# A change to a kernel

A Trainium2 kernel in raw Bass. Each change is traced through the code before it is run; then its result is given, and at the end why.

## The inputs

From the reference program:

~~~python
D_MODEL = 1024
BATCH = 1
SEQ = 256
DEPTH = 2
HEAD_DIM = 64
MIX_WIDTH = 768
MEM_HEADS = 4
MEM_WIDTH = MEM_HEADS * HEAD_DIM
N_MEM = 256
A_Q_HEADS = MIX_WIDTH // HEAD_DIM
A_KV_HEADS = 4
A_GROUP = A_Q_HEADS // A_KV_HEADS
WINDOW = 128
BLOCK = 128
B_HEADS = MIX_WIDTH // (2 * HEAD_DIM)
B_VDIM = 2 * HEAD_DIM
Q_BLOCK = 128
D_FF = 3584
N_EXPERTS = 8
TOP_K = 2
MOE_BLOCK = 128
EPS = 1e-6
NEG_INF = -1e30
N_EVEN = (DEPTH + 1) // 2
N_ODD = DEPTH // 2
A_QW = A_Q_HEADS * HEAD_DIM
A_KVW = A_KV_HEADS * HEAD_DIM
A_IN = A_QW + 2 * A_KVW + MEM_WIDTH
B_IN = 3 * MIX_WIDTH + MEM_WIDTH
OUT_IN = MIX_WIDTH + MEM_WIDTH
kernel_name = 'hybrid_swa_diffattn_memory_moe_encoder'
_drawn_inputs = setup_inputs
def setup_inputs(seed: int = 0) -> dict:
    key = jax.random.key(seed)
    ks = jax.random.split(key, 20)
    f32 = jnp.float32
    def w(k, shape, fan_in):
        return jax.random.normal(k, shape, f32) * fan_in ** -0.5
    x = jax.random.normal(ks[0], (BATCH, SEQ, D_MODEL), f32)
    mem = jax.random.normal(ks[1], (BATCH, N_MEM, D_MODEL), f32)
    norm_g = 1.0 + 0.05 * jax.random.normal(ks[2], (DEPTH, 4, D_MODEL), f32)
    mem_norm_g = 1.0 + 0.05 * jax.random.normal(ks[3], (D_MODEL,), f32)
    w_mem_kv = w(ks[4], (D_MODEL, 2 * MEM_WIDTH), D_MODEL)
    a_w_in = w(ks[5], (N_EVEN, D_MODEL, A_IN), D_MODEL)
    a_sink = 0.5 * jax.random.normal(ks[6], (N_EVEN, A_Q_HEADS), f32)
    a_w_out = w(ks[7], (N_EVEN, OUT_IN, D_MODEL), OUT_IN)
    b_w_in = w(ks[8], (N_ODD, D_MODEL, B_IN), D_MODEL)
    b_lambda = 0.1 * jax.random.normal(ks[9], (N_ODD, 4, HEAD_DIM), f32)
    b_subln_g = 1.0 + 0.05 * jax.random.normal(ks[10], (N_ODD, B_VDIM), f32)
    b_w_out = w(ks[11], (N_ODD, OUT_IN, D_MODEL), OUT_IN)
    ffn_w_gate = w(ks[12], (N_EVEN, D_MODEL, D_FF), D_MODEL)
    ffn_w_up = w(ks[13], (N_EVEN, D_MODEL, D_FF), D_MODEL)
    ffn_w_down = w(ks[14], (N_EVEN, D_FF, D_MODEL), D_FF)
    moe_w_router = w(ks[15], (N_ODD, D_MODEL, N_EXPERTS), D_MODEL)
    moe_w_gate = w(ks[16], (N_ODD, N_EXPERTS, D_MODEL, D_FF), D_MODEL)
    moe_w_up = w(ks[17], (N_ODD, N_EXPERTS, D_MODEL, D_FF), D_MODEL)
    moe_w_down = w(ks[18], (N_ODD, N_EXPERTS, D_FF, D_MODEL), D_FF)
    return {'x': x, 'mem': mem, 'norm_g': norm_g, 'mem_norm_g': mem_norm_g, 'w_mem_kv': w_mem_kv,
            'a_w_in': a_w_in, 'a_sink': a_sink, 'a_w_out': a_w_out,
            'b_w_in': b_w_in, 'b_lambda': b_lambda, 'b_subln_g': b_subln_g, 'b_w_out': b_w_out,
            'ffn_w_gate': ffn_w_gate, 'ffn_w_up': ffn_w_up, 'ffn_w_down': ffn_w_down,
            'moe_w_router': moe_w_router, 'moe_w_gate': moe_w_gate, 'moe_w_up': moe_w_up, 'moe_w_down': moe_w_down}
def setup_inputs(seed=0):
    import zlib
    import numpy as np
    out = dict(_drawn_inputs(seed))
    spreads = {}
    factors = {}
    for name, (base, spread) in spreads.items():
        noise = np.random.default_rng([zlib.crc32(name.encode()), seed]).standard_normal(out[name].shape)
        drawn = base * np.exp(spread * noise) if base else spread * noise
        out[name] = jnp.asarray(drawn.astype(out[name].dtype))
    for name, factor in factors.items():
        out[name] = (out[name] * factor).astype(out[name].dtype)
    return out
~~~

## The kernel

This version passes the check below. Parts that the changes do not touch are left out, as marked.

~~~python
import math
from contextlib import ExitStack
import concourse.bass as bass
from concourse import mybir
F32 = mybir.dt.float32
F32R = mybir.dt.float32r
I32 = mybir.dt.int32
ACT = mybir.ActivationFunctionType
ALU = mybir.AluOpType
AX = mybir.AxisListType.X
P = 128
D = 1024
T = 256
TT = T // P
KC = D // P
# ... lines 16 to 21 left out
WINDOW = 128
DFF = 3584
FCH = 512
NCH = DFF // FCH
FT = FCH // P
NE = 8
EPS = 1e-6
CAP = P
ROUNDS = T // CAP
LAMBDA_INIT = 0.8 - 0.6 * math.exp(-0.3)
# ... lines 32 to 38 stand in the diff
MOE_H = 2 * (B_SLAB + 7)
ROUND_H = 6 * NCH * NE
def slopes(n):
    return [2.0 ** (-8.0 * (i + 1) / n) for i in range(n)]
GROUPS = ([("A", h, 0) for h in range(A_HEADS)] + [("M", h, 0) for h in range(M_HEADS)]
          + [("B", h, c) for h in range(B_HEADS) for c in range(2)] + [("M", h, 0) for h in range(M_HEADS)])
PHASES = [(0, A_HEADS + M_HEADS), (A_HEADS + M_HEADS, len(GROUPS))]
ITEM_OF = {}
for _g, (_k, _h, _c) in enumerate(GROUPS):
    if _k != "B" or _c == 1:
# ... lines 49 to 64 left out
def build_encoder(nc, x, mem, norm_g, mem_norm_g, w_mem_kv, a_w_in, a_sink, a_w_out, b_w_in, b_lambda,
                  b_subln_g, b_w_out, ffn_gate, ffn_up, ffn_down, router, moe_gate, moe_up, moe_down, out):
    ctx = ExitStack()
    with ctx:
# ... lines 69 to 72 left out
        raw = sb("raw", [P, RAW_SLOTS, 4, 512])
        w_hi = sb("w_hi", [P, CUT_SLOTS, 4, 512], F32R)
        w_lo = sb("w_lo", [P, CUT_SLOTS, 4, 512], F32R)
        x_sb = sb("x_sb", [P, TT, D])
        tok = sb("tok", [P, TT, D])
        act_hi = sb("act_hi", [P, KC, T], F32R)
        act_lo = sb("act_lo", [P, KC, T], F32R)
        at_hi = sb("at_hi", [P, FT, T], F32R)
        at_lo = sb("at_lo", [P, FT, T], F32R)
        g_row = sb("g_row", [P, 2, D])
        ident = sb("ident", [P, P])
# ... lines 84 to 90 stand in the diff
        router_sb = sb("router_sb", [P, KC, NE])
        router2 = sb("router2", [P, KC, 2 * NE], F32R)
        cell = sb("cell", [P, 2])
        sink = sb("sink", [P, A_HEADS])
        sink8 = sb("sink8", [P, A_HEADS])
        sub_g = sb("sub_g", [P, 1])
        small = sb("small", [P, 48])
        per_group = sb("per_group", [P, 7, PR, TT])
        rt = sb("rt", [P, 16, TT * NE])
# ... lines 100 to 102 left out
        class Carve:
            def __init__(self):
                self.at = 0
            def __call__(self, *shape):
# ... lines 107 to 109 left out
                assert self.at <= ARENA
# ... lines 111 to 115 left out
        carve = Carve()
        qT = carve(6, T)
        kT = carve(6, T)
        vv = carve(TT, MIX)
        qmT = carve(2, T)
        s_buf = carve(2, TT, T)
        p_buf = carve(PR, TT, T)
        pT = carve(2, TT, T)
        o_raw = carve(6, T)
        sub_r = carve(T)[0:B_HEADS, :]
        sq = carve(2, T)
        lam_in = carve(4, HEAD)
        dist_w = carve(TT, T)
        dist = carve(TT, T)
        mkT = carve(2, T)
        mv = carve(TT, MEMW)
        junk = arena[:, 0:TT * D].rearrange("p (t d) -> p t d", t=TT)
        mem_sb = arena[:, 8192:8192 + TT * D].rearrange("p (t d) -> p t d", t=TT)
        carve = Carve()
# ... lines 135 to 144 stand in the diff
        ms = small[:, 2:4]
        root = small[:, 4:6]
        rstd = small[:, 6:8]
        mx, neg, den, e_sink, inv, tot, inv_l = (per_group[:, i, :, :] for i in range(7))
        lam_s = small[:, 32:34]
        lam_e = small[:, 34:36]
        neg_lam = small[:, 36:37]
        sub_gs = small[:, 37:38]
        over_f = small[:, 42:43]
# ... lines 154 to 158 left out
        bank = [ctx.enter_context(nc.psum_tensor(f"bank{i}", [P, 512], F32)) for i in range(8)]
        landed = [sem(f"landed{i}") for i in range(RAW_SLOTS)]
        early_in = [sem(f"early_in{i}") for i in range(EARLY)]
        cut_hi = sem("cut_hi")
        cut_lo = sem("cut_lo")
# ... lines 164 to 185 left out
        hid_turned, at_hi_done, at_done = sem("hid_turned"), sem("at_hi_done"), sem("at_done")
# ... lines 187 to 190 left out
        picked, gathered, xe_hi, xe_done = sem("picked"), sem("gathered"), sem("xe_hi"), sem("xe_done")
        ye_act, ye_dve = sem("ye_act"), sem("ye_dve")
        picked2, pick_ps, pick_T = sem("picked2"), sem("pick_ps"), sem("pick_T")
# ... lines 194 to 227 left out
        def raw_at(c, turns=0):
            if isinstance(turns, int) and MOE_H <= c + 6 * turns < MOE_H + EARLY:
                i = c + 6 * turns - MOE_H
                return early[:, i, :, :], early_in[i], 16
            if (c + 6 * turns if isinstance(turns, int) else c + 6) >= MOE_H + EARLY:
                c -= EARLY
            slot = c % RAW_SLOTS
            return raw[:, slot, :, :], landed[slot], 16 * (c // RAW_SLOTS + 1) + 16 * turns
        def spread_bank(i):
            return (bank[7], score_bank(len(GROUPS) - 3), score_bank(len(GROUPS) - 2))[i]
        LAST_BANKS = [(1, 3), (0, 2)]
        def turn_bank(k, c):
            return bank[(0 if k == B_N else 4) + c // 2]
        def score_bank(g):
            return bank[(2, 3, 6)[(g - PHASES[g >= PHASES[1][0]][0]) % 3]]
# ... lines 243 to 257 stand in the diff
                else:
                    dst = dst[:, :, 0:view]
                sp.dma_start(dst, src).then_inc(here, 16)
            def load_cols(h, c, w, c0, width):
# ... lines 262 to 272 stand in the diff
            def load_slab(s):
                w, c0, width, _ = slabs[s]
                load_cols(2 * s, 2 * s, w, c0, width)
            sp.dma_start(g_rows[0:8, :], mem_norm_g.rearrange("(c p) -> c p", p=P)).then_inc(gains_in, 16)
            for i in range(2):
                sp.dma_start(g_rows[8 + 16 * i:24 + 16 * i, :],
                             norm_g[i, 0:4:2, :].rearrange("a (c p) -> a c p", p=P)).then_inc(gains_in, 16)
            sp.dma_start(mem_sb, mem[0].rearrange("(t p) d -> p t d", p=P)).then_inc(mem_in, 16)
            load_slab(0)
            sp.dma_start(x_sb[:, :, :], x[0].rearrange("(t p) d -> p t d", p=P)).then_inc(x_in, 16)
            for s in range(1, 7):
                load_slab(s)
            load_chunk(FFN_H, FFN_H, ffn_gate[0], 0)
            load_chunk(FFN_H + 2, FFN_H + 2, ffn_up[0], 0)
            with sp.Fori(1, NCH) as j:
                c = FFN_H - 2
                load_chunk(c + 6 * j, c, ffn_gate[0], j)
                load_chunk(c + 6 * j + 2, c + 2, ffn_up[0], j)
                load_down(c + 6 * j + 4, c + 4, ffn_down[0], j - 1)
            load_down(FFN_H + 40, FFN_H + 40, ffn_down[0], NCH - 1)
            for s in B_PROJ + B_OUT:
# ... lines 294 to 315 stand in the diff
            with sp.If(over > CAP):
                load_experts(ROUND_H)
            for t in range(TT):
                sp.wait_ge(res_done, 7 + t)
                sp.dma_start(out[0, t * P:(t + 1) * P, :], x_sb[:, t, :]).then_inc(stored, 16)
            sp.wait_ge(stored, 16 * TT)
        @block.gpsimd
        def _(pool):
            pool.dma_start(lam_in[:, :, :], b_lambda[0].unsqueeze(0).broadcast_to([P, 4, HEAD])).then_inc(consts_in, 16)
# ... lines 325 to 329 left out
            nc.gpsimd.iota(slot_no[:, :], [[1, P]], base=0, channel_multiplier=0,
                           allow_small_or_imprecise_dtypes=True).then_inc(consts, 1)
            for t in range(TT):
                nc.gpsimd.iota(rev[:, t, :], [[-1, NE]], base=NE, channel_multiplier=0,
                               allow_small_or_imprecise_dtypes=True).then_inc(consts, 1)
            nc.gpsimd.iota(dist_w[:, :, :], [[P, TT], [-1, T]], base=0, channel_multiplier=1,
                           allow_small_or_imprecise_dtypes=True).then_inc(consts, 1)
            pool.wait_ge(pool_step, 2)
            nc.gpsimd.affine_select(out=ident[:, :], in_=ident[:, :], compare_op=ALU.not_equal, fill=1.0,
                                    base=0, pattern=[[-1, P]], channel_multiplier=1).then_inc(consts, 1)
            nc.gpsimd.affine_select(out=before[:, :], in_=ones[:, :], compare_op=ALU.is_gt, fill=0.0,
                                    base=0, pattern=[[1, P]], channel_multiplier=-1).then_inc(consts, 1)
# ... lines 342 to 346 left out
            def load_gain(r):
                if r >= 2:
                    pool.wait_ge(res_done, 2 * (r - 1))
                pool.dma_start(g_row[:, r % 2, :], row_gains[r].unsqueeze(0).broadcast_to([P, D])).then_inc(g_in[r % 2], 16)
# ... lines 351 to 372 left out
            for t in range(TT):
                nc.gpsimd.tensor_tensor(tok[:, t, :], tok[:, t, :], g_row[:, 1, :], ALU.mult).then_inc(rows_done, 1)
        @block.scalar
        def _(act):
            def cut(h, width=512):
                src, here, n = raw_at(h)
                ring = h % CUT_SLOTS
                act.wait_ge(here, n)
                if h >= CUT_SLOTS:
                    act.wait_ge(w_used, h - (CUT_SLOTS - 1))
                nc.scalar.activation(w_hi[:, ring, :, 0:width], src[:, :, 0:width],
                                     ACT.Copy).then_inc(cut_hi, 1)
            def cut_at(c, turns, width=512):
                src, here, n = raw_at(c, turns)
                ring = c % CUT_SLOTS
                act.wait_ge(here, n)
                act.wait_ge(w_used, c - (CUT_SLOTS - 1) + 6 * turns)
                nc.scalar.activation(w_hi[:, ring, :, 0:width], src[:, :, 0:width],
                                     ACT.Copy).then_inc(cut_hi, 1)
# ... lines 392 to 395 left out
            def cut_next(s):
                for h in (2 * s + 2, 2 * s + 3):
                    cut(h, width_of(h))
# ... lines 399 to 407 left out
            def squares_of(src, t):
                nc.scalar.activation(junk[:, t, :], src[:, t, :], ACT.Square,
# ... lines 410 to 414 left out
            def norm(src, tiles_done=None):
                for t in range(TT):
                    if tiles_done:
                        act.wait_ge(tiles_done[0], tiles_done[1] + t)
                    squares_of(src, t)
# ... lines 420 to 435 left out
            def exps(g):
# ... lines 437 to 444 left out
                for t in range(TT):
                    src = score_bank(g)[:, t * T:(t + 1) * T] if kind == "M" else s_buf[:, g % 2, t, :]
                    last = nc.scalar.activation(p_buf[:, b, t, :], src, ACT.Exp, bias=neg[:, b, t:t + 1],
# ... lines 448 to 457 left out
            def finish_block(v):
# ... lines 459 to 462 left out
                src = bank[4 + u % 2][:, 0:T]
                if GROUPS[GROUP_OF[v]][0] == "B":
# ... lines 465 to 467 left out
                    nc.scalar.activation(o_raw[:, h, :], src, ACT.Copy)
                    nc.scalar.activation(sq[:, h % 2, :], src, ACT.Square).then_inc(blk_hi, 1)
                else:
                    nc.scalar.activation(act_hi[:, u % 8, :], src, ACT.Copy).then_inc(blk_hi, 1)
# ... lines 472 to 492 left out
            def first_chunk(c, n, tiles):
                cut(c + 3)
                silu(n, tiles, c)
                cut(c + 4)
                cut(c + 5)
            def silu(n, tiles, h):
                act.wait_ge(w_used, h + 2)
                if not isinstance(n, int) or n >= 1:
                    act.wait_ge(hid_done, n)
                for t in range(tiles):
                    last = nc.scalar.activation(sil[:, t, :], bank[t][:, :], ACT.Silu)
                last.then_inc(silu_done, 1)
            def hidden_hi(n, tiles):
                act.wait_ge(hid_turned, n + 1)
                for t in range(tiles):
# ... lines 508 to 514 stand in the diff
                hidden_hi(n - 1, tiles)
                cut_at(c + 4, turns)
                cut_at(c + 5, turns)
# ... lines 518 to 524 stand in the diff
            norm(mem_sb)
            cut(0, width_of(0))
            act.wait_ge(g_turned, 2)
            turn_rows(0, MEM_N)
            cut(1, width_of(1))
            act.wait_ge(x_in, 16)
            norm(x_sb)
            cut_next(0)
            turn_rows(1, A_N, range(KC // 2))
            evacuate(0)
# ... lines 535 to 554 left out
            cut(FFN_H + 2)
            first_chunk(FFN_H, 0, TT)
            with act.Fori(1, NCH) as j:
                chunk(FFN_H - 2, j, j, TT)
            hidden_hi(NCH - 1, TT)
            load_table(ACT.Sqrt)
            cut(FFN_H + 42)
            act.wait_ge(y_added, 4 * NCH - 1)
            squares_of(y, 0)
            cut(FFN_H + 43)
            root_of(0, 1)
            act.wait_ge(y_added, 4 * NCH + 1)
# ... lines 567 to 590 left out
            cut(MOE_H + 2)
# ... lines 592 to 594 left out
            def gathered_hi(q):
                for i in range(2):
                    act.wait_ge(gathered, 2 * q + i + 1)
                    nc.scalar.activation(act_hi[:, 4 * i:4 * i + 4, 0:P],
                                         bank[1 + 2 * i][:, :].rearrange("p (c t) -> p c t", c=4),
                                         ACT.Copy).then_inc(xe_hi, 1)
            def expert_out(h):
                act.wait_ge(w_used, h + 1)
                nc.scalar.activation(y_e[:, 0:512], bank[4][:, :], ACT.Copy).then_inc(ye_act, 1)
            def copy_pickT(q):
                act.wait_ge(pick_ps, q + 1)
                nc.scalar.activation(pickT[:, :, :].rearrange("p a b -> p (a b)"), bank[7][:, 0:T],
                                     ACT.Copy).then_inc(pick_T, 1)
            def experts(r):
                c = MOE_H + r * ROUND_H
                n0 = NCH + r * NCH * NE
                q0 = r * NE
                gathered_hi(q0)
                first_chunk(c, n0, 1)
                c -= 2
                def rest(e):
                    if not isinstance(e, int) or e >= 1:
                        copy_pickT(q0 + e - 1)
                    chunk(c + 6, 7 * e, n0 + 7 * e + 1, 1)
                    with act.Fori(2, NCH - 1) as j:
# ... lines 620 to 626 stand in the diff
                    expert_out(c + 42 * e + 5)
                    rest(e)
                chunk(c, 7 * (NE - 1), n0 + 7 * (NE - 1), 1)
# ... lines 630 to 636 stand in the diff
            over = act.value_load(over_i[0:1, 0:1], min_val=0, max_val=T)
            with act.If(over > CAP):
                for h in range(3):
                    cut(MOE_H + ROUND_H + h)
                experts(1)
            load_table(ACT.Sqrt)
            act.wait_ge(y_final, 1)
            norm(y)
        @block.vector
        def _(dve):
# ... lines 647 to 652 left out
            def cut(c, turns=0, width=512):
                ring = c % CUT_SLOTS
                dve.wait_ge(cut_hi, c + 1 + 6 * turns)
                nc.vector.tensor_tensor(w_lo[:, ring, :, 0:width], raw_at(c, turns)[0][:, :, 0:width],
                                        w_hi[:, ring, :, 0:width].bitcast(F32), ALU.subtract).then_inc(cut_lo, 1)
            def width_of(h):
                return slabs[h // 2][2] if h // 2 in slabs else 512
            def cut_next(s):
                for h in (2 * s + 2, 2 * s + 3):
                    cut(h, 0, width_of(h))
# ... lines 663 to 670 left out
            def mean_of(t0, t1):
                nc.vector.tensor_scalar(ms[:, t0:t1], ss[:, t0:t1], 1.0 / D, EPS,
# ... lines 673 to 681 left out
            def norm_rows(src):
                for t in range(TT):
                    mean_of_squares(t)
                    inverse_of(t, t + 1)
                    nc.vector.tensor_scalar(tok[:, t, :], src[:, t, :], rstd[:, t:t + 1], None,
                                            ALU.mult).then_inc(normed, 1)
            def turn_rows(k, g, blocks=range(KC)):
                for c in blocks:
                    dve.wait_ge(act_hi_done, 8 * k + c - c % 2 + 2)
                    last = nc.vector.scalar_tensor_tensor(
                        out=act_lo[:, c, :], in0=turn_bank(k, c)[:, (c % 2) * T:(c % 2 + 1) * T],
                        scalar=g_col[:, 8 * g + c:8 * g + c + 1], in1=act_hi[:, c, :].bitcast(F32),
                        op0=ALU.mult, op1=ALU.subtract)
                    if c % 2 == 1:
                        last.then_inc(act_done, 1)
            def out_gains(s, i, r):
# ... lines 698 to 701 left out
                nc.vector.tensor_tensor(tok[:, 1, cols], bank[b + 1][:, :], g_row[:, r % 2, cols],
                                        ALU.mult).then_inc(evac_dve, 1)
                dve.wait_ge(evac_act, TURNS[s] + 1)
                chained(nc.vector.tensor_tensor(tok[:, 0, cols], bank[b][:, :], g_row[:, r % 2, cols], ALU.mult))
            def y_gains(r, t):
                dve.wait_ge(g_in[r % 2], 16 * (r // 2 + 1))
                chained(nc.vector.tensor_tensor(tok[:, t, :], y[:, t, :], g_row[:, r % 2, :], ALU.mult))
# ... lines 709 to 726 left out
            def max_of(g):
# ... lines 728 to 730 left out
                src = score_bank(g)[:, :].rearrange("p (t k) -> p t k", t=TT)
                if kind != "M":
                    slope = slopes(A_HEADS if kind == "A" else B_HEADS)[h]
                    d = dist_w if kind == "A" else dist
                    chained(nc.vector.scalar_tensor_tensor(
                        out=s_buf[:, g % 2, :, :], in0=d[:, :, :], scalar=-slope / SCALE, in1=src,
                        op0=ALU.mult, op1=ALU.add))
                    src = s_buf[:, g % 2, :, :]
                chained(nc.vector.reduce_max(mx[:, b, :], src, AX))
# ... lines 740 to 768 left out
            def finish_block(v):
# ... lines 770 to 774 left out
                else:
                    dve.wait_ge(blk_hi, u + 1)
                    nc.vector.tensor_tensor(act_lo[:, u % 8, :], bank[4 + u % 2][:, 0:T],
                                            act_hi[:, u % 8, :].bitcast(F32), ALU.subtract).then_inc(blk_done, 1)
            def second_cut(s):
                cut(2 * s + 3, 0, width_of(2 * s + 3))
# ... lines 781 to 806 left out
                                        ALU.mult).then_inc(sub_y, 1)
            def sub_los(i):
                dve.wait_ge(sub_hi, i + 1)
                dve.wait_ge(sub_y, i + 1)
                nc.vector.scalar_tensor_tensor(out=act_lo[:, 2 * i:2 * i + 2, :], in0=o_raw[:, 2 * i:2 * i + 2, :],
                                               scalar=sub_gs, in1=act_hi[:, 2 * i:2 * i + 2, :].bitcast(F32),
                                               op0=ALU.mult, op1=ALU.subtract).then_inc(sub_lo, 1)
            def hidden(n, tiles, h):
                dve.wait_ge(silu_done, n + 1)
                dve.wait_ge(w_used, h + 4)
                for t in range(tiles):
                    last = nc.vector.tensor_tensor(hid[:, t, :], bank[2 + t][:, :], sil[:, t, :], ALU.mult)
                last.then_inc(hid_done, 1)
            def hidden_lo(n, tiles):
                dve.wait_ge(at_hi_done, n + 1)
                for t in range(tiles):
                    last = nc.vector.tensor_tensor(at_lo[:, :, t * P:(t + 1) * P],
                                                   bank[6 + t][:, :].rearrange("p (f t) -> p f t", f=FT),
                                                   at_hi[:, :, t * P:(t + 1) * P].bitcast(F32), ALU.subtract)
                last.then_inc(at_done, 1)
            def add_down(m, h, tile_done=None):
                for i in range(4):
                    t, f = i // 2, i % 2
                    if i < 3:
                        dve.wait_ge(down_ps, 3 * m + i + 1)
                    else:
                        dve.wait_ge(w_used, h + 1)
                    dst = y[:, t, 512 * f:512 * f + 512]
                    dve.wait_ge(y_added, 4 * m + i + 1)
                    nc.vector.tensor_tensor(dst, bank[4 + f][:, :], dst, ALU.add).then_inc(y_added, 1)
                    if i == 1 and tile_done:
                        tile_done()
            def chunk(c, turns, n, tiles, after_turn=None, after_hidden=None, down=None, last_cut=True):
                cut(c + 2, turns)
                cut(c + 3, turns)
                hidden_lo(n - 1, tiles)
                if after_turn:
                    after_turn()
                cut(c + 4, turns)
                cut(c + 5, turns)
                hidden(n, tiles, c + 6 * turns)
                if after_hidden:
                    after_hidden()
                cut(c + 6, turns)
                if down is not None:
                    add_down(down, c + 5 + 6 * turns)
                if last_cut:
                    cut(c + 7, turns)
            def first_chunk(c, n, tiles):
                for i in range(3, 6):
                    cut(c + i)
                hidden(n, tiles, c)
# ... lines 859 to 864 left out
            cut(0)
            turn_rows(0, MEM_N)
            cut(1)
# ... lines 868 to 877 left out
            nc.vector.tensor_tensor(router2[:, :, NE:2 * NE], router_sb[:, :, :],
                                    router2[:, :, 0:NE].bitcast(F32), ALU.subtract).then_inc(act_step, 1)
# ... lines 880 to 891 left out
            chained(nc.vector.tensor_tensor(neg_lam, lam_e[:, 1:2], lam_e[:, 0:1], ALU.subtract))
            chained(nc.vector.tensor_scalar(neg_lam, neg_lam, -LAMBDA_INIT, None, ALU.add))
            def last_projection(s, g0):
                cut(2 * s + 2, 0, width_of(2 * s + 2))
# ... lines 896 to 907 left out
            cut(FFN_H + 2)
            first_chunk(FFN_H, 0, TT)
            with dve.Fori(1, NCH) as j:
                chunk(FFN_H - 2, j, j, TT, down=j - 1)
            hidden_lo(NCH - 1, TT)
            cut(FFN_H + 42)
            add_down(NCH - 1, FFN_H + 41, lambda: (dve.wait_ge(y_added, 4 * NCH - 1), y_gains(1, 0)))
            dve.wait_ge(y_added, 4 * NCH + 1)
            add_y(1)
            norm_rows(x_sb)
            cut(FFN_H + 43)
# ... lines 919 to 946 left out
            def top(src, best, eq, first, mask):
                chained(nc.vector.reduce_max(best, src, AX))
                chained(nc.vector.tensor_tensor(eq, src, per_expert(best), ALU.is_equal))
                chained(nc.vector.tensor_tensor(eq, eq, rev, ALU.mult))
                chained(nc.vector.reduce_max(first, eq, AX))
                chained(nc.vector.tensor_tensor(mask, eq, per_expert(first), ALU.is_equal))
# ... lines 953 to 956 left out
            nc.vector.tensor_tensor(m_d, m2, m1, ALU.subtract).then_inc(gap, 1)
# ... lines 958 to 967 left out
            def pick_rows(dst, e, done):
                for t in range(TT):
                    col = NE * t
                    last = nc.vector.tensor_scalar(dst[:, t, :], slot_no[:, :],
                                                   rt[:, 9, :][:, bass.ds(e + col, 1)],
                                                   rt[:, 8, :][:, bass.ds(e + col, 1)], ALU.is_equal, ALU.mult)
                last.then_inc(done, 1)
            def gathered_lo(q):
                for i in range(2):
                    dve.wait_ge(xe_hi, 2 * q + i + 1)
                    nc.vector.tensor_tensor(act_lo[:, 4 * i:4 * i + 4, 0:P],
                                            bank[1 + 2 * i][:, :].rearrange("p (c t) -> p c t", c=4),
                                            act_hi[:, 4 * i:4 * i + 4, 0:P].bitcast(F32),
                                            ALU.subtract).then_inc(xe_done, 1)
            def expert_out(h):
                dve.wait_ge(w_used, h + 1)
                nc.vector.tensor_copy(y_e[:, 512:1024], bank[5][:, :]).then_inc(ye_dve, 1)
# ... lines 985 to 993 left out
            def experts(r):
                c = MOE_H + r * ROUND_H
                n0 = NCH + r * NCH * NE
                q0 = r * NE
                gathered_lo(q0)
                first_chunk(c, n0, 1)
                c -= 2
                def rest(e):
                    prev = not isinstance(e, int) or e >= 1
                    q = q0 + e - 1
                    chunk(c + 6, 7 * e, n0 + 7 * e + 1, 1,
                          (lambda: add_scattered(q, e - 1, 0)) if prev else None,
                          (lambda: add_scattered(q, e - 1, 1)) if prev else None)
                    with dve.Fori(2, NCH - 1) as j:
# ... lines 1008 to 1014 stand in the diff
                    chunk(c, 7 * e, n0 + 7 * e, 1)
                    expert_out(c + 42 * e + 5)
                    pick_rows(pick2, e - 1, picked2)
                    rest(e)
                chunk(c, 7 * (NE - 1), n0 + 7 * (NE - 1), 1)
# ... lines 1020 to 1026 stand in the diff
                for t in range(TT):
                    add_scattered(q0 + NE - 1, NE - 1, t, LAST_BANKS[t])
                dve.wait_ge(y_acc, 2 * NE * (r + 1) + 1)
            pick_rows(pick, 0, picked)
            dve.wait_ge(pos_ps, 2)
            chained(nc.vector.tensor_copy(counts, bank[5][:, 0:NE]))
            chained(nc.vector.reduce_max(over_f, counts, AX))
            nc.vector.tensor_copy(over_i[:, :], over_f).then_inc(routed, 1)
            dve.wait_ge(routed, 1)
            cut(MOE_H + 2)
            over = dve.value_load(over_i[0:1, 0:1], min_val=0, max_val=T)
            experts(0)
            with dve.If(over > CAP):
                nc.vector.tensor_scalar(pos, pos, -float(CAP), None, ALU.add).then_inc(moved, 1)
                dve.wait_ge(moved, 1)
                for h in range(3):
                    cut(MOE_H + ROUND_H + h)
                pick_rows(pick, 0, picked)
# ... lines 1045 to 1049 left out
        def _(pe):
            def three(o, l_hi, l_lo, r_hi, r_lo, start, stop):
                nc.tensor.matmul(o, l_hi, r_hi, start=start, stop=False)
                nc.tensor.matmul(o, l_hi, r_lo, start=False, stop=False)
                return nc.tensor.matmul(o, l_lo, r_hi, start=False, stop=stop)
            def project(s, k_ready=None, between=None):
# ... lines 1056 to 1060 left out
                for i in range(2):
# ... lines 1062 to 1065 left out
                    pe.wait_ge(cut_lo, h + 1)
                    for b, job in enumerate(jobs):
                        for a in range(4):
                            k = 4 * i + a
                            o = bank[first_bank(s) + b]
                            if job[0] == "T":
                                c0 = job[1]
                                lh, ll = (m[:, ring, a, c0:c0 + P] for m in (w_hi, w_lo))
                                last = three(o[:, 0:T], lh, ll, act_hi[:, k, :], act_lo[:, k, :], k == 0, k == KC - 1)
                            else:
                                _, c0, w, t, _ = job
                                last = three(o[:, 0:w], act_hi[:, k, t * P:(t + 1) * P], act_lo[:, k, t * P:(t + 1) * P],
# ... lines 1078 to 1080 left out
                    if between and i == 0:
                        between()
# ... lines 1083 to 1183 left out
            def gate_or_up(h, c, first_bank, tiles, k_ready=None, rows_of=None):
                for i in range(2):
# ... lines 1186 to 1188 left out
                    if rows_of is not None:
                        pe.wait_ge(xe_done, 2 * rows_of + i + 1)
                    pe.wait_ge(cut_lo, h + i + 1)
                    for t in range(tiles):
                        for a in range(4):
                            k = 4 * i + a
                            last = three(bank[first_bank + t][:, :], act_hi[:, k, t * P:(t + 1) * P],
# ... lines 1196 to 1199 left out
            def turn_hidden(n, tiles):
                pe.wait_ge(hid_done, n + 1)
                for t in range(tiles):
                    for f in range(FT):
                        last = nc.tensor.transpose(bank[6 + t][:, f * P:(f + 1) * P], hid[:, t, f * P:(f + 1) * P],
                                                   ident[:, :])
                last.then_inc(hid_turned, 1)
            def dense_down(h, c, n):
                pe.wait_ge(at_done, n + 1)
                pe.wait_ge(cut_lo, h + 2)
                for i in range(4):
                    t, f = i // 2, i % 2
                    pe.wait_ge(y_added, 4 * n + max(i, 1))
                    for a in range(FT):
                        ring = (c + a // 2) % CUT_SLOTS
                        col = (a % 2) * D + 512 * f
                        r_hi, r_lo = (m[:, ring, :, :].rearrange("p a n -> p (a n)")[:, col:col + 512]
                                      for m in (w_hi, w_lo))
                        last = three(bank[4 + f][:, :], at_hi[:, a, t * P:(t + 1) * P], at_lo[:, a, t * P:(t + 1) * P],
                                     r_hi, r_lo, a == 0, a == FT - 1)
                        if i == 3 and a % 2 == 1:
# ... lines 1221 to 1227 stand in the diff
                    pe.wait_ge(cut_lo, h + i + 1)
                    for a in range(2):
                        for f in range(2):
                            col = a * D + 512 * f
                            r_hi, r_lo = (m[:, ring, :, :].rearrange("p a n -> p (a n)")[:, col:col + 512]
                                          for m in (w_hi, w_lo))
# ... lines 1234 to 1240 stand in the diff
            pe.wait_ge(g_turned, 2)
            turn_rows(0)
            project(0, 0, lambda: (pe.wait_ge(act_done, 4), turn_rows(1)))
            pe.wait_ge(act_done, 8)
            for s in A_PROJ[:-1]:
                project(s)
            project(A_PROJ[-1], None, lambda: first_scores(0))
            pe.wait_ge(evac_act, TURNS[A_PROJ[-1]] + 1)
            pe.wait_ge(evac_dve, TURNS[A_PROJ[-1]] + 1)
# ... lines 1250 to 1256 left out
            with pe.Fori(1, NCH) as j:
# ... lines 1258 to 1260 left out
                turn_hidden(j - 1, TT)
                gate_or_up(c + 6 * j + 2, c + 2, 2, TT)
                dense_down(c + 6 * j + 4, c + 4, j - 1)
            turn_hidden(NCH - 1, TT)
            dense_down(FFN_H + 40, FFN_H + 40, NCH - 1)
# ... lines 1266 to 1297 left out
            def gather(q):
                pe.wait_ge(picked, q + 1)
                for k in range(KC):
                    for t in range(TT):
                        last = nc.tensor.matmul(bank[1 + 2 * (k // 4)][:, (k % 4) * P:(k % 4 + 1) * P],
                                                tok[:, t, k * P:(k + 1) * P], pick[:, t, :],
# ... lines 1304 to 1306 left out
            def turn_pick(q):
                pe.wait_ge(picked2, q + 1)
                for t in range(TT):
                    last = nc.tensor.transpose(bank[7][:, t * P:(t + 1) * P], pick2[:, t, :], ident[:, :])
                last.then_inc(pick_ps, 1)
            def scatter(q, t, banks=(1, 3)):
# ... lines 1313 to 1318 left out
                for f in range(2):
                    last = nc.tensor.matmul(bank[banks[f]][:, :], pickT[:, t, :], y_e[:, 512 * f:512 * f + 512],
                                            start=True, stop=True)
                last.then_inc(scattered, 1)
            def experts(r):
                c = MOE_H + r * ROUND_H
                n0 = NCH + r * NCH * NE
                q0 = r * NE
                if r >= 1:
                    pe.wait_ge(y_acc, 2 * q0 + 1)
                gather(q0)
                pe.wait_ge(silu_done, n0)
# ... lines 1331 to 1337 stand in the diff
                    if mid:
                        mid()
# ... lines 1340 to 1346 stand in the diff
                    if prev:
                        turn_pick(q)
                    chunk(c + 42 * e + 6, n0 + 7 * e + 1, True, False,
                          (lambda: scatter(q, 0)) if prev else None,
                          (lambda: scatter(q, 1)) if prev else None)
                    with pe.Fori(2, NCH - 1) as j:
                        chunk(c + 42 * e + 6 * j, n0 + 7 * e + j)
                    last = isinstance(e, int) and e == NE - 1
                    def next_rows():
# ... lines 1356 to 1362 stand in the diff
                    rest(e)
# ... lines 1364 to 1371 stand in the diff
            experts(0)
            pe.wait_ge(routed, 1)
            over = pe.value_load(over_i[0:1, 0:1], min_val=0, max_val=T)
            with pe.If(over > CAP):
                experts(1)
_INS = ['x', 'mem', 'norm_g', 'mem_norm_g', 'w_mem_kv', 'a_w_in', 'a_sink', 'a_w_out', 'b_w_in', 'b_lambda',
        'b_subln_g', 'b_w_out', 'ffn_w_gate', 'ffn_w_up', 'ffn_w_down', 'moe_w_router', 'moe_w_gate', 'moe_w_up',
        'moe_w_down']
_OUTS = [((1, T, D), 'float32')]
def kernel(**inputs):
# ... lines 1382 to 1397 left out
~~~

## The check

Each version is built for the chip and then run in the instruction-level simulator with its race detector on. The run must end, and the outputs must be finite and agree with the reference within bounds. A version can fail by a data race, a semaphore race, a deadlock, NaN or inf, wrong values, a read of memory that it has not written, or a refusal by the build. The simulator fills memory that was never written with NaN and refuses most reads of bytes that still belong to an earlier tile. The race detector takes semaphore waits and drains, with what follows from them, as order. Queue order serves between TensorE's matmuls and transposes, except in the row-tile case below; on another engine it does not order a compute instruction's write after an earlier compute instruction's read, whatever the distance. It also counts as data races, when nothing orders them, two engines on one PSUM bank and 32-partition quadrant, reads included; two matmuls from different row tiles of one tiling mode into one bank and quadrant; and two Pool instructions in which different Q7 cores both read or both write the same 16 partitions, the cores being counted from each operand's start partition. A wait on an engine's compute instruction covers its earlier compute instructions. Most reads of SBUF or PSUM bytes last written under another tensor's name are refused, padding included.

## Change 1, to the kernel above

~~~diff
--- before.py
+++ after.py
@@ -32,7 +32,7 @@
 FAR = 1e32
 SCALE = HEAD ** -0.5
 RAW_SLOTS = 6
-EARLY = 4
+EARLY = 5
 CUT_SLOTS = 3
 FFN_H = 14
 B_SLAB = 7 + 3 * NCH
@@ -84,7 +84,7 @@
         ones = sb("ones", [P, P])
         before = sb("before", [P, P])
         slot_no = sb("slot_no", [P, P])
-        ARENA = 14080
+        ARENA = 14336
         arena = sb("arena", [P, ARENA])
         g_rows = sb("g_rows", [40, P])
         g_col = sb("g_col", [P, 40])
@@ -135,10 +135,10 @@
         hid = carve(TT, FCH)
         sil = carve(TT, FCH)
         y = carve(TT, D)
-        y_e = carve(D)
-        pick = carve(TT, P)
-        pick2 = carve(TT, P)
-        pickT = carve(TT, P)
+        pick = hid[:, 1, 0:TT * P].rearrange("p (t c) -> p t c", t=TT)
+        pick2 = hid[:, 1, TT * P:2 * TT * P].rearrange("p (t c) -> p t c", t=TT)
+        pickT = sil[:, 1, 0:TT * P].rearrange("p (t c) -> p t c", t=TT)
+        y_e = g_row[:, 1, :]
         early = carve(EARLY, 4, 512)
         ss = small[:, 0:2]
         ss4 = small[:, 44:48].rearrange("p (a b) -> p a b", a=2)
@@ -243,15 +243,16 @@
         block = ctx.enter_context(nc.Block())
         @block.sync
         def _(sp):
-            def load(h, c, src, view=None, moe=None):
-                if moe == "early":
+            def load(h, c, src, view=None, moe=False):
+                if moe and isinstance(h, int) and h < MOE_H + EARLY:
                     i = h - MOE_H
                     sp.wait_ge(sub_lo, B_HEADS // 2)
                     dst, here = early[:, i, :, :], early_in[i]
                 else:
                     slot = (c - (EARLY if moe else 0)) % RAW_SLOTS
                     if not isinstance(h, int) or h >= RAW_SLOTS:
-                        sp.wait_ge(cut_lo, h - (RAW_SLOTS - 1) - (EARLY if moe == "first" else 0))
+                        first = moe and isinstance(h, int) and h < MOE_H + EARLY + RAW_SLOTS
+                        sp.wait_ge(cut_lo, h - (RAW_SLOTS - 1) - (EARLY if first else 0))
                     dst, here = raw[:, slot, :, :], landed[slot]
                 if view is None:
                     dst = dst.rearrange("p a n -> p (a n)").rearrange("p (q n) -> p q n", q=2)
@@ -262,11 +263,11 @@
                 v = w.rearrange("(k p) f -> p k f", p=P)
                 for i in range(2):
                     load(h + i, c + i, v[:, 4 * i:4 * i + 4, c0:c0 + width], width)
-            def load_chunk(h, c, w, j, moe=None):
+            def load_chunk(h, c, w, j, moe=False):
                 v = w.rearrange("(k p) (j f) -> j p k f", p=P, f=FCH)[j]
                 for i in range(2):
                     load(h + i, c + i, v[:, 4 * i:4 * i + 4, :], FCH, moe)
-            def load_down(h, c, w, j, moe=None):
+            def load_down(h, c, w, j, moe=False):
                 v = w.rearrange("(j q p) n -> j p q n", q=FT, p=P)[j]
                 for i in range(2):
                     load(h + i, c + i, v[:, 2 * i:2 * i + 2, :], None, moe)
@@ -294,22 +295,22 @@
                 load_slab(s)
             def load_experts(base):
                 c = MOE_H + base
-                start = "later" if base else "early"
-                load_chunk(c, c, moe_gate[0, 0], 0, start)
-                load_chunk(c + 2, c + 2, moe_up[0, 0], 0, start)
+                load_chunk(c, c, moe_gate[0, 0], 0, True)
+                load_chunk(c + 2, c + 2, moe_up[0, 0], 0, True)
                 c -= 2
-                def chunk(h, e, j, e_down, j_down, moe="later"):
-                    load_chunk(h, c, moe_gate[0, e], j, moe)
-                    load_chunk(h + 2, c + 2, moe_up[0, e], j, moe)
-                    load_down(h + 4, c + 4, moe_down[0, e_down], j_down, moe)
-                chunk(c + 6, 0, 1, 0, 0, "later" if base else "first")
-                with sp.Fori(2, NCH) as j:
+                def chunk(h, e, j, e_down, j_down):
+                    load_chunk(h, c, moe_gate[0, e], j, True)
+                    load_chunk(h + 2, c + 2, moe_up[0, e], j, True)
+                    load_down(h + 4, c + 4, moe_down[0, e_down], j_down, True)
+                for j in (1, 2):
+                    chunk(c + 6 * j, 0, j, 0, j - 1)
+                with sp.Fori(3, NCH) as j:
                     chunk(c + 6 * j, 0, j, 0, j - 1)
                 with sp.Fori(1, NE) as e:
                     chunk(c + 42 * e, e, 0, e - 1, NCH - 1)
                     with sp.Fori(1, NCH) as j:
                         chunk(c + 42 * e + 6 * j, e, j, e, j - 1)
-                load_down(c + ROUND_H, c + ROUND_H, moe_down[0, NE - 1], NCH - 1, "later")
+                load_down(c + ROUND_H, c + ROUND_H, moe_down[0, NE - 1], NCH - 1, True)
             load_experts(0)
             sp.wait_ge(routed, 1)
             over = sp.value_load(over_i[0:1, 0:1], min_val=0, max_val=T)
@@ -508,7 +509,7 @@
                     last = nc.scalar.activation(at_hi[:, :, t * P:(t + 1) * P],
                                                 bank[6 + t][:, :].rearrange("p (f t) -> p f t", f=FT), ACT.Copy)
                 last.then_inc(at_hi_done, 1)
-            def chunk(c, turns, n, tiles, extra=None):
+            def chunk(c, turns, n, tiles, extra=None, last_cut=True):
                 cut_at(c + 2, turns)
                 cut_at(c + 3, turns)
                 silu(n, tiles, c + 6 * turns)
@@ -518,7 +519,8 @@
                 if extra:
                     extra()
                 cut_at(c + 6, turns)
-                cut_at(c + 7, turns)
+                if last_cut:
+                    cut_at(c + 7, turns)
             act.wait_ge(cell_set, 1)
             load_table(ACT.Sqrt)
             act.wait_ge(mem_in, 16)
@@ -620,7 +622,8 @@
                         chunk(c, 7 * e + j, n0 + 7 * e + j, 1)
                     last = isinstance(e, int) and e == NE - 1
                     chunk(c + 36, 7 * e, n0 + 7 * e + 6, 1,
-                          None if last else (lambda: gathered_hi(q0 + e + 1)))
+                          (lambda: copy_pickT(q0 + e)) if last else (lambda: gathered_hi(q0 + e + 1)),
+                          last_cut=not last)
                 rest(0)
                 with act.Fori(1, NE - 1) as e:
                     chunk(c, 7 * e, n0 + 7 * e, 1)
@@ -630,7 +633,7 @@
                 expert_out(c + 42 * (NE - 1) + 5)
                 rest(NE - 1)
                 hidden_hi(n0 + NE * NCH - 1, 1)
-                copy_pickT(q0 + NE - 1)
+                cut(c + ROUND_H + 1)
                 expert_out(c + ROUND_H + 1)
             experts(0)
             act.wait_ge(routed, 1)
@@ -1008,7 +1011,7 @@
                         chunk(c, 7 * e + j, n0 + 7 * e + j, 1)
                     last = isinstance(e, int) and e == NE - 1
                     chunk(c + 36, 7 * e, n0 + 7 * e + 6, 1,
-                          None if last else (lambda: pick_rows(pick, e + 1, picked)),
+                          (lambda: pick_rows(pick2, e, picked2)) if last else (lambda: pick_rows(pick, e + 1, picked)),
                           None if last else (lambda: gathered_lo(q0 + e + 1)), last_cut=not last)
                 rest(0)
                 with dve.Fori(1, NE - 1) as e:
@@ -1020,7 +1023,6 @@
                 expert_out(c + 42 * (NE - 1) + 5)
                 pick_rows(pick2, NE - 2, picked2)
                 rest(NE - 1)
-                pick_rows(pick2, NE - 1, picked2)
                 hidden_lo(n0 + NE * NCH - 1, 1)
                 cut(c + ROUND_H + 1)
                 expert_out(c + ROUND_H + 1)
@@ -1221,7 +1223,7 @@
                             last.then_inc(w_used, 1)
                     if i < 3:
                         last.then_inc(down_ps, 1)
-            def expert_down(h, c, n, first, last_chunk):
+            def expert_down(h, c, n, first, last_chunk, between=None):
                 pe.wait_ge(at_done, n + 1)
                 for i in range(2):
                     ring = (c + i) % CUT_SLOTS
@@ -1234,7 +1236,8 @@
                             last = three(bank[4 + f][:, :], at_hi[:, 2 * i + a, 0:P], at_lo[:, 2 * i + a, 0:P],
                                          r_hi, r_lo, first and i == 0 and a == 0, last_chunk and i == 1 and a == 1)
                     last.then_inc(w_used, 1)
-                return last
+                    if between and i == 0:
+                        between()
             pe.wait_ge(consts, 6)
             pe.wait_ge(gains_in, 16 * 3)
             nc.tensor.transpose(bank[0][:, 0:40], g_rows[:, :], ident[0:40, 0:40]).then_inc(g_turned, 1)
@@ -1331,7 +1334,7 @@
                 gate_or_up(c, c, 0, 1, rows_of=q0)
                 gate_or_up(c + 2, c + 2, 2, 1)
                 c -= 2
-                def chunk(h, n, first=False, last=False, mid=None, late=None, rows_of=None):
+                def chunk(h, n, first=False, last=False, mid=None, late=None, rows_of=None, in_down=None):
                     pe.wait_ge(silu_done, n)
                     gate_or_up(h, c, 0, 1, rows_of=rows_of)
                     turn_hidden(n - 1, 1)
@@ -1340,7 +1343,7 @@
                     gate_or_up(h + 2, c + 2, 2, 1)
                     if late:
                         late()
-                    expert_down(h + 4, c + 4, n - 1, first, last)
+                    expert_down(h + 4, c + 4, n - 1, first, last, in_down)
                 def rest(e):
                     prev = not isinstance(e, int) or e >= 1
                     q = q0 + e - 1
@@ -1356,7 +1359,11 @@
                         if prev:
                             pe.wait_ge(y_acc, 2 * q + 3)
                         gather(q0 + e + 1)
-                    chunk(c + 42 * e + 36, n0 + 7 * e + 6, late=None if last else next_rows)
+                    if last:
+                        chunk(c + 42 * e + 36, n0 + 7 * e + 6, late=lambda: turn_pick(q0 + e),
+                              in_down=lambda: turn_hidden(n0 + 7 * e + 6, 1))
+                    else:
+                        chunk(c + 42 * e + 36, n0 + 7 * e + 6, late=next_rows)
                 rest(0)
                 with pe.Fori(1, NE - 1) as e:
                     chunk(c + 42 * e, n0 + 7 * e, last=True, rows_of=q0 + e)
@@ -1364,8 +1371,6 @@
                 e = NE - 1
                 chunk(c + 42 * e, n0 + 7 * e, last=True, rows_of=q0 + e)
                 rest(e)
-                turn_hidden(n0 + NE * NCH - 1, 1)
-                turn_pick(q0 + NE - 1)
                 expert_down(c + ROUND_H, c + ROUND_H, n0 + NE * NCH - 1, False, True)
                 for t in range(TT):
                     scatter(q0 + NE - 1, t, LAST_BANKS[t])
~~~

### Trace

1. The hunks in order.
 - EARLY goes 4 to 5 and ARENA 14080 to 14336.
 - `pick`, `pick2` become views of `hid[:, 1]`, `pickT` of `sil[:, 1]`, `y_e` of `g_row[:, 1, :]`; `early` moves down in the arena.
 - `load` decides "early" and "first" from `h`; `load_chunk`/`load_down` take a boolean; `load_experts` unrolls j = 1, 2.
 - ACT `chunk` gains `last_cut`; the last chunk does `copy_pickT` as its extra, and a later `cut(c + ROUND_H + 1)` replaces the old `copy_pickT`.
 - DVE does the last `pick_rows(pick2, ...)` inside the last chunk.
 - PE `expert_down` gains `between`, `chunk` gains `in_down`; the last `turn_pick` moves before the down projection and the last `turn_hidden` into its middle (bank 6, `hid_turned`, `at_hi`, `at_lo`).

2. Arena sum in fp32 columns: hid 1024, sil 1024, y 2048, so `early` starts at 4096; 5 x 2048 = 10240 gives 14336, equal to ARENA. Named SBUF tensors: raw 48 KiB, w_hi and w_lo 48, x_sb and tok 16, act 16, at 8, g_row 8, four [P, P] 2, arena 56: 202 KiB or 206848 bytes. The printed small ones add about 3 KB, so about 209.8 KB against about 208 KiB (about 212,800 bytes). Some allocation lines are left out, so the sum cannot be finished, but growth is only 1 KiB and the printed part fits.

3. Does `early` now overwrite live bytes? New bytes are 4096 to 5888 and 14080 to 14336. In the attention layout vv is 3072-4608, qmT 4608-5120, s_buf 5120-6144. The old range already held mv and slot 1's tail of s_buf. PE reads vv and qmT before the last memory-head product that reads mv, and the same `sp.wait_ge(sub_lo, B_HEADS // 2)` protects mv; group 27 uses slot 1 of s_buf, after group 26 in slot 0. The wait that frees the later reads covers the earlier ones on each engine. Closed as far as the printed lines go.

4. Slots. MOE_H = 2 * (28 + 7) = 70, so h = 70..74 are early. Loader, j = 1: h = 74 with `early[:, 4]`; h = 75 has c = 69, slot (69 - 5) % 6 = 4; `raw_at(75)` gives 70 % 6 = 4. The slot's prior user is h = 64, and the wait is 75 - 5 - 5 = 65. At h = 80 (j = 2) the wait is 70, prior user 69. At h = 81, no longer first, the wait is 76, prior user 75. The loop from j = 3 starts at h = 86 with wait 81, prior user 80. Symbolic turns: c = 70 gives 76 >= 75, so EARLY is subtracted; slot 65 % 6 = 5, landed 16 * 11 + 16 * turns, matching h = 70 + 6 * turns. Round two starts at 406, and 401 % 6 = 5 continues. Closed.

5. The aliased buffers. The experts call `silu` and `hidden` with tiles = 1, touching only `hid[:, 0]` and `sil[:, 0]`. `junk` covers arena 0-2048, thus all three pick buffers, but the norm's squares precede routing, and the final `norm(y)` waits `y_final`, after the scatters. `y_e` in `g_row[:, 1, :]`: the last printed reader is Pool's `tok` multiply with `rows_done`; the gather must read that tok, though PE's wait on it is in left-out lines. ACT and DVE write `y_e` after `w_used` from PE work that follows the gather. All are F32 views, legal for PE, ACT and DVE.

6. The last chunk, r = 0, e = 7, c = 68: h = 398, n = n0 + 55. DVE: cuts 400 and 401, `hidden_lo(n - 1)`, `pick_rows(pick2, 7, picked2)`, cuts 402 and 403, `hidden`, cut 404. picked2 reaches 8 (six in the loop, one for NE - 2, this one), which `turn_pick(7)` awaits. pick2's earlier reader, `turn_pick(6)`, precedes the scatters that DVE already added. ACT: cuts 400, 401, silu, `hidden_hi(n - 1)`, cuts 402, 403, `copy_pickT(7)` needing pick_ps 8, cut 404.

7. Deadlock? PE's up weights need cut_lo 401 and 402, done before pick_rows. `expert_down` i = 0 needs cut_lo 403; ACT's cut 402 needs w_used 400. `turn_hidden(n0 + 55)` needs hid_done n0 + 56; DVE's `hidden` needs silu_done and `w_used` 402, met by the up projection. Cut 404 needs w_used 402. The deferred 405 = c + 337 needs w_used 403, met by down i = 0. No cycle appears.

8. Bank 6 at the moved `turn_hidden`: its previous readers, `hidden_hi(n - 1)` and `hidden_lo(n - 1)`, are before at_done n0 + 55, for which `expert_down` waits. The transpose into bank 6 is therefore ordered, and the accumulation in banks 4 and 5 is not disturbed.

9. Is `at_hi` still being read when the moved transpose signals? PE order in `expert_down(402, ..., n0 + 54)`: i = 0 reads `at_hi[:, 2 * i + a, 0:P]` for blocks 0 and 1; then `if between and i == 0: between()` runs `turn_hidden(n0 + 55, 1)` and raises hid_turned to n0 + 56; then i = 1 reads blocks 2 and 3 of `at_hi` and `at_lo`, still the hidden values of n0 + 54.
 ACT, after cut 404, skips 405 and runs `hidden_hi(n0 + 55, 1)`: `act.wait_ge(hid_turned, n + 1)`, then writes `at_hi[:, :, t * P:(t + 1) * P]`, all four blocks of the same columns 0:128.

10. Does another wait hold ACT until i = 1 has read? ACT's strongest `w_used` wait before it is 402, from `cut_at(404)`. Down i = 1 raises w_used to 404. `cut(405)` stands after `hidden_hi` and needs only 403. `copy_pickT` waits pick_ps, raised before the down projection. hid_turned covers PE work up to the transpose only; the Trainium skill's TensorE page has matmuls complete in program order, so i = 1's twelve matmuls follow the signal. In the old code the transpose stood after the whole `expert_down`, so its signal also covered these reads. Ordinary chunks keep that order: `turn_hidden(n - 1)` comes after the preceding down projection.

11. The second half follows: `hidden_lo(n0 + 55, 1)` on DVE waits at_hi_done from ACT and writes all of `at_lo[:, :, 0:128]`, also unordered with i = 1's reads of `at_lo`. Its `cut(404)` waits only cut_hi. There is one buffer for each of at_hi and at_lo, with no alternate half for tiles = 1.

12. Forecast: loads, aliases and semaphore counts close, but the last transpose releases ACT to overwrite `at_hi` while PE's second half of the previous down projection may still read it. This missing order exists on every run of round 0, and the detector should report the SBUF race. Wrong values would depend on timing and rank below it.

Verdict before the run: it fails with a data race (chance of passing: 4 in 100).

### Result

The version failed with a data race.

~~~text
RaceCondition: Single-core race (core 0)
WRITE(at_hi) without proper synchronization with prior op READ(at_hi) which is PE instruction #6805, but this WRITE is only synchronized with PE instructions through #6800.
Prior Instruction I-7235 :  PE Matmult out=[dt.float32@bank5_set:[[512, 128], [1, 512]]] in=[dt.float32r@w_lo_set+2560:[[6144, 128], [1, 512]], dt.float32r@at_hi_set+512:[[1024, 128], [1, 128]]] start_tensor_calc=False stop_tensor_calc=False tile_size=(128, 128) tile_position=(0, 0) 
Current Instruction I-1722 : ACT Activation wait:S[hid_turned]>=63 out=[dt.float32r@at_hi_set:[[1024, 128], [256, 4], [1, 128]]] in=[dt.float32@bank6_set:[[512, 128], [1, 512]], 0, 1, 0] func=ActivationFunctionType.Copy  update:S[at_hi_done]++1
~~~

## Trying a fix

Steps 9 and 10 found it: #6800 fits the moved transpose, which raises `hid_turned` to 63; #6805 is the second half's block 2 read, `at_hi_set+512`. The last `hidden_hi` needs a wait on that half, whose final matmul raises `w_used` to 404, `c + ROUND_H`.

~~~diff
--- before.py
+++ after.py
@@ -633,4 +633,5 @@
                 expert_out(c + 42 * (NE - 1) + 5)
                 rest(NE - 1)
+                act.wait_ge(w_used, c + ROUND_H)
                 hidden_hi(n0 + NE * NCH - 1, 1)
                 cut(c + ROUND_H + 1)
~~~

The count of 404 arrives on the last matmul that reads the old `at_hi` and `at_lo`; DVE's `hidden_lo` inherits the order through `at_hi_done`. PE reaches 404 with cuts through 403, which stand before the wait on both engines, so no cycle arises. In round two the count is 740, from the same formula. The transpose stays in the middle and no space is added. A fault in left-out lines or after this point remains possible. Chance of passing: 90 in 100.

The patched version passed the check.

The run confirms that waiting for 404 before the last `hidden_hi` closes the reported race, and that the kernel completes; it was not run on a chip. Whether this input took round two, with its count of 740, is not shown. The patch cures the fault and keeps the transpose in the middle. It gives up the overlap of that block's `hidden_hi` and `hidden_lo` with the second half's matmuls.

## Why change 1 failed

The check decides it: a write by one engine must be ordered after another engine's earlier read of the same bytes, by waits or drains and what follows from them. A signal from a TensorE instruction covers only work issued up to it. The passing kernel ran this transpose after the whole `expert_down`, so in-order completion covered the reads. A result on a chip can be harmed too: the Trainium skill's overview says engines run in parallel and unsynchronised access to one memory is a real hazard. Not run on one.

The trace in hindsight. The forecast was right. Step 9 decided it and step 10 closed off every other wait; the recounted 63, 402, 403 and 404 hold, and so do step 4's slots and step 2's 206848 bytes. Step 11's "no alternate half for tiles = 1" holds for what the code uses, not for what is allocated: `at_hi` and `at_lo` are [P, FT, T] with T = 256, and with tiles = 1 columns 128:256 stand idle. Its second hazard, DVE writing `at_lo` under the i = 1 reads, is unreported in the message; in the patched version DVE inherits ACT's order through `at_hi_done`. Steps 2, 3 and 5 rested partly on left-out lines; the patched version keeps the arena, slots and aliases, and its pass supports them for the build and the simulator only.

To carry over. When a signalling TensorE instruction is moved into the middle of a group of matmuls, check what its semaphore used to cover: whoever waits on that signal may overwrite operands that later matmuls of the group still read only if something else, such as a wait on the group's last matmul, orders the write after those reads.
